# A change to a kernel

A Trainium2 kernel in raw Bass. Each change is traced through the code before it is run; then its result is given, and at the end why.

## The inputs

From the reference program:

~~~python
D_MODEL = 1024
BATCH = 1
SEQ = 256
DEPTH = 2
N_MIXERS = 3
CHUNK = 64
D_FF = 2816
LN_EPS = 1e-5
NORM_EPS = 1e-6
DN_ALPHA = (2 * DEPTH) ** 0.25
DN_BETA = (8 * DEPTH) ** -0.25
GLA_HEADS = 4
GLA_DK = D_MODEL // (2 * GLA_HEADS)
GLA_DV = D_MODEL // GLA_HEADS
GLA_KEY = GLA_HEADS * GLA_DK
GLA_VAL = GLA_HEADS * GLA_DV
GLA_RANK = 16
GLA_TAU = 16.0
GLA_SPLITS = (GLA_KEY, GLA_KEY, GLA_VAL, GLA_VAL, GLA_RANK)
RET_HEADS = 4
RET_DK = D_MODEL // RET_HEADS
RET_DV = 2 * D_MODEL // RET_HEADS
RET_KEY = RET_HEADS * RET_DK
RET_VAL = RET_HEADS * RET_DV
RET_SPLITS = (RET_KEY, RET_KEY, RET_VAL, RET_VAL)
ROPE_BASE = 10000.0
SSD_INNER = 2 * D_MODEL
SSD_HEADDIM = 64
SSD_HEADS = SSD_INNER // SSD_HEADDIM
SSD_GROUPS = 4
SSD_HPG = SSD_HEADS // SSD_GROUPS
SSD_STATE = 128
SSD_CONV = 4
SSD_CONV_DIM = SSD_INNER + 2 * SSD_GROUPS * SSD_STATE
SSD_SPLITS = (SSD_INNER, SSD_CONV_DIM, SSD_HEADS)
N_LAYERS_A = len(range(0, DEPTH, N_MIXERS))
DEPTH_2 = 1
HEAD_DIM = 64
def setup_inputs(seed=0):
    out = dict(first_inputs(seed))
    for name, value in second_inputs(seed + 1).items():
        if name != "x":
            out[name + "_2"] = value
    return out
def setup_inputs(seed=0):
    import zlib
    import numpy as np
    out = dict(_drawn_inputs(seed))
    spreads = {}
    factors = {'gla_b_gate': 5.616,
     'gla_norm_g': 8.0,
     'ret_norm_g': 24.624,
     'b_forget_2': 64.0,
     'ln1_b_2': 2.925,
     'ln2_b_2': 2.869}
    for name, (base, spread) in spreads.items():
        noise = np.random.default_rng([zlib.crc32(name.encode()), seed]).standard_normal(out[name].shape)
        drawn = base * np.exp(spread * noise) if base else spread * noise
        out[name] = __import__('jax').numpy.asarray(drawn.astype(out[name].dtype))
    for name, factor in factors.items():
        out[name] = (out[name] * factor).astype(out[name].dtype)
    return out
~~~

## The kernel

This version passes the check below. Parts that the changes do not touch are left out, as marked.

~~~python
from contextlib import ExitStack
import concourse.bass as bass
import numpy as np
from concourse import mybir
F32 = mybir.dt.float32
F32R = mybir.dt.float32r
U32 = mybir.dt.uint32
ALU = mybir.AluOpType
ACT = mybir.ActivationFunctionType
AX_X = mybir.AxisListType.X
P = 128
D = 1024
TOK = 256
TB = TOK // P
KC = D // P
# ... lines 16 to 22 left out
GLA_HEADS, GLA_DK, GLA_DV, GLA_RANK, GLA_TAU = 4, 128, 256, 16, 16.0
# ... lines 24 to 52 left out
def build(nc, io):
    ctx = ExitStack()
    with ctx:
        def sb(name, shape, dt=F32, where=ctx):
            return where.enter_context(nc.sbuf_tensor(name, shape, dt))
# ... lines 58 to 68 left out
        g_bg = sb("gla_b_gate", [P, GLA_HEADS])
# ... lines 70 to 75 left out
        x_hi, x_lo = x_both[:, :, 0, :], x_both[:, :, 1, :]
# ... lines 77 to 82 left out
        bank = ctx.enter_context(nc.psum_tensor("psum", [P, 8, NCOL], F32))
# ... lines 84 to 93 left out
        with ExitStack() as ph:
            g_qT = sb("gla_qT", [P, GLA_HEADS, TOK], F32, ph)
            g_kT = sb("gla_kT", [P, GLA_HEADS, TOK], F32, ph)
            g_v = sb("gla_v", [P, TB, D], F32, ph)
            g_r = sb("gla_r", [P, TB, D], F32, ph)
            g_z = sb("gla_z", [P, GLA_HEADS, TOK], F32, ph)
            g_t = sb("gla_t", [P, GLA_HEADS, TOK], F32, ph)
            g_cum = sb("gla_cum", [P, GLA_HEADS, TOK], F32, ph)
            g_up = sb("gla_exp_cum", [P, GLA_HEADS, TOK], F32, ph)
            g_dn = sb("gla_exp_minus_cum", [P, GLA_HEADS, TOK], F32, ph)
            g_end = sb("gla_exp_to_end", [P, GLA_HEADS, TOK], F32, ph)
            g_kend = sb("gla_k_end", [P, TB, GLA_HEADS * GLA_DK], F32, ph)
            g_s = sb("gla_scores", [P, TB, GLA_HEADS, P], F32, ph)
            g_state = sb("gla_state", [P, 3, GLA_HEADS, GLA_DV], F32, ph)
            g_tail = sb("gla_w_low", [P, KC, P], F32, ph)
            g_tail_hi = sb("gla_w_low_hi", [P, KC, P], F32R, ph)
# ... lines 110 to 116 stand in the diff
            chunk_mask = g_cst[:, TOK:TOK + GLA_HEADS * P]
        with ExitStack() as ph:
            r_qk = sb("ret_qkT", [P, 2, KC, TOK], F32, ph)
            r_v = sb("ret_v", [P, TB, 2 * D], F32, ph)
            r_g = sb("ret_g", [P, TB, 2 * D], F32, ph)
            r_rot = sb("ret_rot", [P, 2, 2, 2, TOK], F32, ph)
# ... lines 123 to 174 left out
        turned, turned_hi, operand_ready = sem("turned"), sem("turned_hi"), sem("operand_ready")
# ... lines 176 to 178 left out
        dve_step, pool_step, act_step = sem("dve_step"), sem("pool_step"), sem("act_step")
        out_stored = sem("out_stored")
        gla_loaded, ret_loaded, att_loaded = sem("gla_loaded"), sem("ret_loaded"), sem("att_loaded")
# ... lines 182 to 186 left out
        upd_ready, state_ready, gla_o = sem("upd_ready"), sem("state_ready"), sem("gla_o")
        ss_ready, gate_ready, mixed = sem("ss_ready"), sem("gate_ready"), sem("mixed")
# ... lines 189 to 191 left out
        unit_copied = sem("unit_copied")
# ... lines 193 to 205 left out
        pairs = [work[:, 0:2, :], work[:, 2:4, :]]
        quarter_pair = [pairs[0], pairs[0], pairs[1], pairs[0]]
        ret_hi = lambda c: r_hi2[:, c:c + 2, :] if c < KC else x_hi[:, c - KC:c - KC + 2, :]
        block_acc = lambda tb: acc[:, 2 * tb:2 * tb + 2, :]
# ... lines 210 to 216 left out
        order = ["ln1", "gla", "ln2", "ln3", "ln4", "ret", "ln5", "ln6", "mrg", "ln7"]
        turns, at = {"x": 0}, KC // 2
        for what in order:
            turns[what] = at
# ... lines 221 to 227 left out
        sig_of = lambda half, b: sig[3 if (half, b) == (1, 2) else b]
# ... lines 229 to 231 left out
        def _(sp):
            sp.dma_start(xn[:, 0, :], io["x"][0]).then_inc(x_loaded[0], 16)
            for n in range(RING):
                if n == 2:
                    sp.dma_start(xn[:, 1, :], io["x"][1]).then_inc(x_loaded[1], 16)
                sp.dma_start(raw[:, n, :], io["weights"][n]).then_inc(weight_loaded[n], 16)
            rounds = (N_TILES - RING) // RING
            with sp.Fori(0, rounds) as i:
                for n in range(RING, 2 * RING):
                    src = io["weights"][bass.ds(sp.snap(i * RING + n), 1)].rearrange("a p n -> (a p) n")
                    sp.wait_ge(lo_split, i * RING + (n - RING + 1))
                    sp.dma_start(raw[:, n % RING, :], src).then_inc(weight_loaded[n % RING], 16)
            for n in range(RING * (rounds + 1), N_TILES):
                sp.wait_ge(lo_split, n - RING + 1)
                sp.dma_start(raw[:, n % RING, :], io["weights"][n]).then_inc(weight_loaded[n % RING], 16)
            for tb in range(TB):
                for b in range(2):
                    cols = slice(b * NCOL, (b + 1) * NCOL)
                    sp.wait_ge(xn_ready, 4 * 7 + 2 * tb + b + 1)
                    sp.dma_start(io["out"][tb][:, cols], xn[:, tb, cols]).then_inc(out_stored, 16)
            sp.wait_ge(out_stored, 16 * 2 * TB)
        @block.gpsimd
        def _(pool):
# ... lines 255 to 260 left out
            def inverse_root(out, var, scale, eps, n):
                powers[0] += 1
                pool.wait_ge(var_ready, powers[0])
                link(nc.gpsimd.tensor_scalar(out, var, scale, eps, ALU.mult, ALU.add))
                nc.gpsimd.tensor_tensor(out, out, minus_half[:, 0:n], ALU.pow).then_inc(rstd_ready, 1)
            link(nc.gpsimd.memset(minus_half[:, :], -0.5))
            def split_lo_piece(n, ln):
                s = slot_of(n)
                pool.wait_ge(piece_hi, ln)
                nc.gpsimd.tensor_tensor(w_lo[:, s, 0:POOL_COLS], raw[:, s, 0:POOL_COLS], w_hi[:, s, 0:POOL_COLS].bitcast(F32),
                                        ALU.subtract).then_inc(piece_split, 1)
            def load_rows(ln):
                for j in range(2):
                    pool.dma_start(ln_rows[:, j, :], io["ln_rows"][2 * (ln - 1) + j:2 * (ln - 1) + j + 1, :]
                                   .to_broadcast([P, D])).then_inc(rows_loaded, 16)
            def residual(tb, alpha):
                nc.gpsimd.tensor_scalar(resid[:, tb, :], xn[:, tb, :], alpha, 0.0, ALU.mult, ALU.add).then_inc(resid_ready, 1)
            def layer_norm(ln):
                for tb in range(TB):
                    inverse_root(ln_rstd[:, tb:tb + 1], variance[:, tb:tb + 1], 1.0, LN_EPS, 1)
                    if ln < 8 and tb == 0:
                        pool.wait_ge(xn_ready, 4 * (ln - 1) + 2)
                        split_lo_piece(LAYER_STARTS[ln] + 1, ln)
                if ln < 8:
                    pool.wait_ge(xn_ready, 4 * ln)
                    for tb in range(TB):
                        residual(tb, ALPHA if ln < 6 else ALPHA_2)
                    load_rows(ln + 1)
            for tb in range(TB):
                pool.wait_ge(x_loaded[tb], 16)
                residual(tb, ALPHA)
# ... lines 292 to 310 stand in the diff
            layer_norm(4)
            for u in range(4):
                for j in range(2):
                    pool.wait_ge(rot_ready, 2 * u + j + 1)
                    head = 2 * (u % 2) + j
                    qk = r_qk[:, u // 2, 2 * head:2 * head + 2, :]
                    by_cos, by_sin = r_rot[:, j, 0], r_rot[:, j, 1]
                    nc.gpsimd.tensor_tensor(qk[:, 0, :], by_cos[:, 0, :], by_sin[:, 1, :], ALU.subtract)
                    nc.gpsimd.tensor_tensor(qk[:, 1, :], by_sin[:, 0, :], by_cos[:, 1, :], ALU.add).then_inc(rope_done, 1)
            pool.wait_ge(ret_loaded, 32)
            def head_gain(h):
                pool.wait_ge(unit_copied, 3 + h)
                for tb in range(TB):
                    cols = slice(h * RET_DV, (h + 1) * RET_DV)
                    last = nc.gpsimd.tensor_tensor(r_g[:, tb, cols], r_g[:, tb, cols], r_gain, ALU.mult)
                last.then_inc(gate_ready, 1)
# ... lines 327 to 334 left out
            for br in range(2):
                for g, (tb, heads) in enumerate(groups):
                    pool.wait_ge(weight_ready, 3 * br + g + 1)
                    for h in heads:
                        p = a_p[:, h, block_cols(tb)]
                        last = nc.gpsimd.tensor_scalar(p, p, a_sum[:, tb, h:h + 1], 0.0, ALU.mult, ALU.add)
# ... lines 341 to 344 left out
        def _(act):
# ... lines 346 to 350 left out
            def split_hi(n, i=0, first_piece=False):
# ... lines 352 to 357 left out
                if first_piece:
                    nc.scalar.activation(w_hi[:, s, 0:POOL_COLS], raw[:, s, 0:POOL_COLS], ACT.Copy).then_inc(piece_hi, 1)
                whole = slice(POOL_COLS if first_piece else 0, 2 * D)
                nc.scalar.activation(w_hi[:, s, whole], raw[:, s, whole], ACT.Copy).then_inc(hi_split, 1)
            def turn_hi(what, hi, banks, swap=0):
                for b in banks:
                    act.wait_ge(turned, turns[what] + b + 1)
                    nc.scalar.activation(hi[:, 2 * b:2 * b + 2, :], two(work[:, (b + swap) % 4, :]), ACT.Copy).then_inc(turned_hi, 1)
            def rows_hi(what, tb, banks):
                for b in range(2):
                    act.wait_ge(turned, turns[what] + 2 * tb + b + 1)
                    nc.scalar.activation(x_hi[:, 4 * b:4 * b + 4, tb * P:(tb + 1) * P],
                                         banks[:, b, :].rearrange("p (c t) -> p c t", c=4),
                                         ACT.Copy).then_inc(turned_hi, 1)
            def layer_norm(ln, end):
                for tb in range(TB):
                    act.wait_ge(mean_ready, 2 * (ln - 1) + tb + 1)
                    link(nc.scalar.activation(squares[:, :], xn[:, tb, :], ACT.Square, bias=scaled_mean[:, tb:tb + 1],
                                              scale=D ** -0.5, accum_out=variance[:, tb:tb + 1]))
                    act.sem_inc(var_ready, 1)
                    if ln == 8:
                        continue
                    if tb == 0 and ln != 2:
                        split_hi(end)
                    if tb == 0 and ln == 2:
# ... lines 383 to 385 left out
                    rows_hi(f"ln{ln}", tb, block_acc(tb))
                    if tb == 0 and ln != 2:
                        split_hi(end + 1, first_piece=True)
            def ffn(n0, f):
# ... lines 390 to 393 left out
                def hidden_hi(j, slot, src, i=0):
                    nc.scalar.activation(hid_hi[:, 2 * slot:2 * slot + 2, :], src, ACT.Copy).then_inc(hid_hi_done, 1)
# ... lines 396 to 408 left out
                def summed_step(j, i=0):
# ... lines 410 to 414 left out
                    for at, banks in halves_of(j):
                        nc.scalar.activation(gate_up[:, at:at + 2, :], against_lo(banks), ACT.Copy).then_inc(against_lo_copied, 1)
# ... lines 417 to 427 left out
            def unit(n, u, out, func=ACT.Copy, scale=1.0):
# ... lines 429 to 431 left out
                ins = nc.scalar.activation(out, src, func, scale=scale)
                ins.then_inc(pair_free[u % 2], 1)
                split_hi(n + 4)
            act.dma_start(ident, io["constants"][:, 0, :]).then_inc(ident_loaded, 16)
            rows_hi("x", 0, block_acc(0))
            split_hi(0)
            split_hi(1)
            rows_hi("x", 1, block_acc(1))
            split_hi(2)
            ffn(N_FFN0, 0)
# ... lines 442 to 448 stand in the diff
            nc.scalar.activation(g_tail_hi[:, :, :], g_tail[:, :, :], ACT.Copy).then_inc(tail_hi_done, 1)
            unit(n, 0, g_v[:, :, 0:512])
            act.wait_ge(low_ready, 1)
            nc.scalar.activation(g_low[:, :], acc[0:GLA_RANK, 0, 0:TOK], ACT.Copy).then_inc(low_copied, 1)
            flat = lambda t: t.rearrange("p h t -> p (h t)")
# ... lines 454 to 457 left out
            unit(n + 4, 2, as_pair(g_qT[:, :, :]), scale=GLA_DK ** -0.5)
            act.wait_ge(cum_ready, 1)
            nc.scalar.activation(g_up[:, :, :], g_cum[:, :, :], ACT.Exp, scale=1.0 / GLA_TAU)
            nc.scalar.activation(g_dn[:, :, :], g_cum[:, :, :], ACT.Exp, scale=-1.0 / GLA_TAU)
            nc.scalar.activation(g_end[:, :, :], g_end[:, :, :], ACT.Exp, scale=1.0 / GLA_TAU).then_inc(exp_ready, 1)
            unit(n + 6, 3, as_pair(g_kT[:, :, :]))
            split_hi(n + 11)
# ... lines 465 to 476 stand in the diff
                act.sem_inc(var_ready, 1)
            act.wait_ge(weights_used, n + 10)
            nc.scalar.activation(g_r[:, :, 0:512], pairs[0], ACT.Silu).then_inc(pair_free[0], 1)
            gate_copied(4)
            split_hi(n + 12)
            split_hi(n + 13)
            square_sums(0)
            act.wait_ge(weights_used, n + 12)
# ... lines 485 to 493 stand in the diff
            ffn(N_FFN1, 1)
            layer_norm(3, N_FFN2)
            ffn(N_FFN2, 2)
            act.dma_start(r_cst[:, :], io["ret_constants"]).then_inc(ret_loaded, 16)
            layer_norm(4, N_RET)
# ... lines 499 to 506 left out
            act.dma_start(r_gain, io["ret_gain"].to_broadcast([P, RET_DV])).then_inc(ret_loaded, 16)
# ... lines 508 to 510 left out
            def quarter_hi(h):
                for b in range(2):
                    act.wait_ge(turned, turns["ret"] + 2 * h + b + 1)
                    nc.scalar.activation(ret_hi(4 * h + 2 * b), two(quarter_pair[h][:, b, :]), ACT.Copy).then_inc(turned_hi, 1)
            for u in range(8, 12):
# ... lines 516 to 521 left out
                act.sem_inc(unit_copied, 1)
# ... lines 523 to 531 left out
            act.dma_start(a_tail[:, :, :], io["att_w_small"]).then_inc(att_loaded, 16)
            act.dma_start(a_cst[:, :, :], io["att_constants"]).then_inc(att_loaded, 16)
            act.dma_start(a_bf[:, :], io["b_forget"].to_broadcast([P, HEADS])).then_inc(att_loaded, 16)
            layer_norm(6, N_SEC)
            n = N_SEC
            def part(u, out, scale=1.0, mid=None):
                split_hi(n + 2 * u + 3)
                if mid:
                    mid()
                act.wait_ge(weights_used, n + 2 * u + 2)
                nc.scalar.activation(out, pairs[u % 2], ACT.Copy, scale=scale).then_inc(pair_free[u % 2], 1)
# ... lines 543 to 548 left out
            def copy_sums():
                act.wait_ge(cum_f, 1)
                nc.scalar.activation(a_c[:, :, :], acc[:, 1, 0:TB * HEADS].rearrange("p (t h) -> p t h", t=TB), ACT.Copy)
                nc.scalar.activation(a_cT[:, :], acc[0:HEADS, 0, 0:TOK], ACT.Copy, scale=-1.0).then_inc(cT_copied, 1)
            def softmax_exp(br, g):
                tb, heads = groups[g]
                act.wait_ge(max_ready, 3 * br + g + 1)
                for h in heads:
# ... lines 557 to 559 left out
            def pt_copy(br, heads):
                for h in heads:
                    act.wait_ge(p_turned, 8 * br + h + 1)
                    nc.scalar.activation(a_pt[:, h, :], acc[:, h % 4, 0:CAUSAL], ACT.Copy).then_inc(pt_act, 1)
            def out_hi(br):
                act.wait_ge(o_ready, br + 1)
                nc.scalar.activation(as_pair(a_oh[:, 4 * br:4 * br + 4, :]), acc[:, 0:2, :], ACT.Copy).then_inc(o_hi_done, 1)
            def stick_ln(r):
# ... lines 568 to 570 left out
                link(nc.scalar.activation(a_pt[:, rows, :], a_pt[:, rows, :], ACT.Exp, scale=-1.0))
# ... lines 572 to 576 left out
            def gate(j):
                kind, half, b = merge[j]
# ... lines 579 to 587 left out
            nc.scalar.activation(a_tail_hi[:, :, :], a_tail[:, :, :], ACT.Copy).then_inc(tail_hi_done, 1)
# ... lines 589 to 592 left out
            nc.scalar.activation(a_ki[0:rows, :], acc[0:rows, 0, 0:TOK], ACT.Copy).then_inc(small_copied, 1)
            def copy_small():
                act.wait_ge(small_turned, 1)
                nc.scalar.activation(a_wf[:, :, :], acc[:, 1, 0:64].rearrange("p (t c) -> p t c", t=TB)[:, :, 0:24],
                                     ACT.Copy).then_inc(wf_copied, 1)
# ... lines 598 to 659 left out
            turn_hi("mrg", x_hi, range(2), swap=2)
            split_hi(n + 42)
            turn_hi("mrg", x_hi, range(2, 4), swap=2)
# ... lines 663 to 668 left out
            def hidden2_hi(slot, src):
                nc.scalar.activation(hid_hi[:, 4 * slot:4 * slot + 4, :].rearrange("p (a b) t -> p a (b t)", a=2), src,
                                     ACT.Copy).then_inc(hid_hi_done, 1)
            def ff2_step(s, i=0):
# ... lines 673 to 677 left out
                for at, banks in wide_halves(s):
                    nc.scalar.activation(gate_up[:, at:at + 2, :], against_lo(banks), ACT.Copy).then_inc(against_lo_copied, 1)
# ... lines 680 to 694 left out
        def _(dve):
# ... lines 696 to 702 left out
            def split_lo(n, i=0):
# ... lines 704 to 707 left out
                nc.vector.tensor_tensor(w_lo[:, s, :], raw[:, s, :], w_hi[:, s, :].bitcast(F32),
                                        ALU.subtract).then_inc(lo_split, 1)
            def turn_lo(what, hi, lo, banks, swap=0):
                for b in banks:
                    dve.wait_ge(turned_hi, turns[what] + b + 1)
                    pair = lambda t: t[:, 2 * b:2 * b + 2, :]
                    nc.vector.tensor_tensor(pair(lo), two(work[:, (b + swap) % 4, :]), pair(hi).bitcast(F32),
                                            ALU.subtract).then_inc(operand_ready, 1)
            def rows_lo(what, tb, banks, which=(0, 1)):
                for b in which:
                    dve.wait_ge(turned_hi, turns[what] + 2 * tb + b + 1)
                    part = lambda t: t[:, 4 * b:4 * b + 4, tb * P:(tb + 1) * P]
                    nc.vector.tensor_tensor(part(x_lo), banks[:, b, :].rearrange("p (c t) -> p c t", c=4),
                                            part(x_hi).bitcast(F32), ALU.subtract).then_inc(operand_ready, 1)
            def layer_norm(ln, end, scale):
# ... lines 723 to 728 stand in the diff
                            dve.wait_ge(weights_used, end)
                        else:
                            dve.wait_ge(acc_ready, 3 * (ln - 1) + 2 * tb + b + 1)
                        evacuated = nc.vector.scalar_tensor_tensor(
                            out=xn[:, tb, cols], in0=acc[:, 2 * tb + b, :], scalar=scale, in1=resid[:, tb, cols],
                            op0=ALU.mult, op1=ALU.add, accum_out=row_sum[:, 2 * tb + b:2 * tb + b + 1])
                    link(evacuated)
                    sums = [row_sum[:, 2 * tb + b:2 * tb + b + 1] for b in range(2)]
                    nc.vector.tensor_scalar(scaled_mean[:, tb:tb + 1], sums[0], sums[1], -D ** -1.5,
                                            ALU.add, ALU.mult).then_inc(mean_ready, 1)
                    link(nc.vector.tensor_scalar(minus_mean[:, tb:tb + 1], sums[0], sums[1], -1.0 / D, ALU.add, ALU.mult))
                    halves = [slice(b * NCOL, (b + 1) * NCOL) for b in range(2)]
                    def centre(cols):
                        link(nc.vector.scalar_tensor_tensor(
                            out=resid[:, tb, cols], in0=xn[:, tb, cols], scalar=minus_mean[:, tb:tb + 1],
                            in1=ln_rows[:, 0, cols], op0=ALU.add, op1=ALU.mult))
                    def normalise(cols):
# ... lines 746 to 752 stand in the diff
                    centre(halves[0] if apart else slice(0, D))
                    if ln < 8 and tb == 1:
                        dve.wait_ge(hi_split, end + 2)
                        split_lo_rest(slice(POOL_COLS, POOL_COLS + NCOL))
                    count[0] += 1
                    dve.wait_ge(rstd_ready, count[0])
                    normalise(halves[0])
                    if ln < 8 and tb == 1:
                        dve.wait_ge(piece_split, ln)
                        split_lo_rest(slice(POOL_COLS + NCOL, TILE)).then_inc(lo_split, 1)
                    if apart:
                        centre(halves[1])
                    normalise(halves[1])
                    if ln < 8:
                        if tb == 0 and ln != 2:
                            split_lo(end)
# ... lines 769 to 775 stand in the diff
                def hidden(j, up, i=0):
                    dve.wait_ge(silu_done, i * 3 + j + 1)
                    nc.vector.tensor_tensor(hid[:, 0:2, :], silu_g[:, :, :], up, ALU.mult).then_inc(hid_done, 1)
                def hidden_lo(j, slot, src, i=0):
                    dve.wait_ge(hid_hi_done, i * 3 + j + 1)
                    nc.vector.tensor_tensor(hid_lo[:, 2 * slot:2 * slot + 2, :], src,
                                            hid_hi[:, 2 * slot:2 * slot + 2, :].bitcast(F32),
                                            ALU.subtract).then_inc(hid_ready, 1)
# ... lines 784 to 795 left out
                def summed_step(j, i=0):
# ... lines 797 to 800 left out
                    for part, (at, banks) in enumerate(halves_of(j)):
                        dve.wait_ge(against_lo_copied, i * 6 + 2 * summed_before(f, j) + part + 1)
                        nc.vector.tensor_tensor(gate_up[:, at:at + 2, :], against_hi(banks), gate_up[:, at:at + 2, :],
# ... lines 804 to 815 left out
            rows_lo("x", 0, block_acc(0))
            split_lo(0)
            split_lo(1)
            rows_lo("x", 1, block_acc(1))
# ... lines 820 to 823 left out
            def tail_lo(lo, whole, hi, count):
                dve.wait_ge(tail_hi_done, count)
                nc.vector.tensor_tensor(lo[:, :, :], whole[:, :, :], hi[:, :, :].bitcast(F32), ALU.subtract).then_inc(tail_ready, 1)
            dve.wait_ge(gla_loaded, 16 * 5)
# ... lines 828 to 833 left out
            for h in range(GLA_HEADS):
# ... lines 835 to 837 left out
            nc.vector.scalar_tensor_tensor(out=g_t[:, :, :], in0=g_z[:, :, :], scalar=-1.0, in1=g_z[:, :, :],
                                           op0=ALU.mult, op1=ALU.min).then_inc(naz_ready, 1)
            split_lo(n + 6)
            dve.wait_ge(ln1p_ready, 1)
            link(nc.vector.scalar_tensor_tensor(out=g_z[:, :, :], in0=g_z[:, :, :], scalar=0.0, in1=g_t[:, :, :],
                                                op0=ALU.min, op1=ALU.subtract))
            for h in range(GLA_HEADS):
                last = nc.vector.tensor_tensor_scan(g_cum[:, h, :], chunk_keep, g_z[:, h, :], 0.0, ALU.mult, ALU.add)
            link(last)
            cum_c = g_cum[:, :, :].rearrange("p h (c t) -> p (h c) t", t=CHUNK)
            nc.vector.tensor_tensor(g_end[:, :, :].rearrange("p h (c t) -> p (h c) t", t=CHUNK),
                                    cum_c[:, :, CHUNK - 1:CHUNK].to_broadcast([P, 16, CHUNK]), cum_c,
                                    ALU.subtract).then_inc(cum_ready, 1)
# ... lines 851 to 855 left out
            nc.vector.tensor_tensor(g_qT[:, :, :], g_qT[:, :, :], g_up[:, :, :], ALU.mult)
            nc.vector.tensor_tensor(g_end[:, :, :], g_kT[:, :, :], g_end[:, :, :], ALU.mult)
            nc.vector.tensor_tensor(g_dn[:, :, :], g_kT[:, :, :], g_dn[:, :, :], ALU.mult).then_inc(dec_ready, 1)
# ... lines 859 to 865 left out
            def state(c):
                dve.wait_ge(upd_ready, c + 1)
                src = (block_acc(1) if c == 0 else pairs[0]).rearrange("p a (b v) -> p (a b) v", b=2)
                if c == 0:
                    nc.vector.tensor_copy(g_state[:, 0], src).then_inc(state_ready, 1)
                    return
                dve.wait_ge(state_ready, c)
                for h in range(GLA_HEADS):
                    end = c * CHUNK + CHUNK - 1
                    last = nc.vector.scalar_tensor_tensor(out=g_state[:, c, h, :], in0=g_state[:, c - 1, h, :],
                                                          scalar=g_up[:, h, end:end + 1], in1=src[:, h, :],
                                                          op0=ALU.mult, op1=ALU.add)
                last.then_inc(state_ready, 1)
# ... lines 879 to 900 stand in the diff
            ffn(N_FFN1, 1)
            layer_norm(3, N_FFN2, 0.5)
            ffn(N_FFN2, 2)
            layer_norm(4, N_RET, 0.5)
            n = N_RET
# ... lines 906 to 908 left out
            for u in range(4):
# ... lines 910 to 912 left out
                for j in range(2):
# ... lines 914 to 916 left out
                    nc.vector.tensor_tensor(r_rot[:, j, 0], src, cos.rearrange("p (b t) -> p b t", b=1)
                                            .to_broadcast([P, 2, TOK]), ALU.mult)
                    last = nc.vector.tensor_tensor(r_rot[:, j, 1], src, sin.rearrange("p (b t) -> p b t", b=1)
                                                   .to_broadcast([P, 2, TOK]), ALU.mult)
# ... lines 921 to 924 left out
            for u in range(5, 8):
# ... lines 926 to 928 left out
                if u == 5:
                    for h in range(RET_HEADS):
                        dve.wait_ge(rs_ready, h + 1)
                        nc.vector.tensor_tensor(r_s[:, h, :], acc[:, h, 0:CAUSAL], decay[:, h, :],
                                                ALU.mult).then_inc(rs_decayed, 1)
# ... lines 934 to 942 left out
            def normed_output(tb):
                count[0] += 1
                dve.wait_ge(rstd_ready, count[0])
                for h in range(RET_HEADS):
                    i = 4 * tb + h
                    cols = slice(h * RET_DV, (h + 1) * RET_DV)
                    last = nc.vector.tensor_scalar(r_o[:, tb, cols], acc[:, h, :], mv[:, i, 0:1], rstd[:, i:i + 1],
                                                   ALU.subtract, ALU.mult)
# ... lines 951 to 957 stand in the diff
                for b in range(2):
                    c = 4 * h + 2 * b
                    dve.wait_ge(turned_hi, turns["ret"] + 2 * h + b + 1)
                    nc.vector.tensor_tensor(r_lo[:, c:c + 2, :], two(quarter_pair[h][:, b, :]), ret_hi(c).bitcast(F32),
                                            ALU.subtract).then_inc(operand_ready, 1)
# ... lines 963 to 991 left out
            def index_scores(p):
# ... lines 993 to 997 left out
                for b in range(2):
                    for i in range(per):
                        h = first + 2 * i + b
                        src = relu[:, p % 2, b * NCOL + i * width:b * NCOL + (i + 1) * width]
                        if h == 0:
                            link(nc.vector.tensor_scalar(score, src, a_wf[:, tb, h:h + 1], None, ALU.mult))
                        else:
                            link(nc.vector.scalar_tensor_tensor(out=score, in0=src, scalar=a_wf[:, tb, h:h + 1],
                                                                in1=score, op0=ALU.mult, op1=ALU.add))
# ... lines 1007 to 1012 left out
            def logits(br, g):
                tb, heads = groups[g]
                cols, width = block_cols(tb), TOK if tb else P
                if br == 0:
                    for h in heads:
                        last = nc.vector.scalar_tensor_tensor(
                            out=a_p[:, h, cols], in0=negdist[:, cols], scalar=2.0 ** -(h + 1), in1=a_sc[:, 0, cols],
                            op0=ALU.mult, op1=ALU.add)
                    link(last)
                dve.wait_ge(logits_ready, 3 * br + g + 1)
                for h in heads:
                    b, i = h % 2, (h - heads[0]) // 2
                    src = acc[:, 2 * ((g + br) % 2) + b, i * width:(i + 1) * width]
                    last = nc.vector.tensor_tensor_reduce(
                        out=a_p[:, h, cols], in0=src, in1=a_p[:, h, cols] if br == 0 else causal[:, cols],
                        scale=1.0, scalar=-3.4e38, op0=ALU.add, op1=ALU.max, accum_out=a_max[:, 0, tb, h:h + 1])
                link(last)
                hs = slice(heads[0], heads[-1] + 1)
                if br == 0:
                    nc.vector.tensor_scalar(a_max[:, 1, tb, hs], a_max[:, 0, tb, hs], -1.0, None, ALU.mult).then_inc(max_ready, 1)
# ... lines 1033 to 1035 left out
                nc.vector.tensor_tensor(a_max[:, 1, tb, hs], a_c[:, tb, hs], a_max[:, 0, tb, hs], ALU.subtract).then_inc(max_ready, 1)
            def inverse_sums(br, g):
                tb, heads = groups[g]
                dve.wait_ge(exp_done, 3 * br + g + 1)
                hs = slice(heads[0], heads[-1] + 1)
# ... lines 1041 to 1045 left out
            def out_lo(br):
                dve.wait_ge(o_hi_done, br + 1)
                part = lambda t: as_pair(t[:, 4 * br:4 * br + 4, :])
                nc.vector.tensor_tensor(part(a_ol), acc[:, 0:2, :], part(a_oh).bitcast(F32), ALU.subtract).then_inc(o_done, 1)
            strict4 = strict.rearrange("p (h c) -> p h c", h=1).to_broadcast([P, 4, CAUSAL])
            z = acc[:, 0:4, 0:CAUSAL]
            def stick_logs(r):
# ... lines 1053 to 1057 left out
                nc.vector.tensor_tensor(a_pt[:, rows, :], a_pt[:, rows, :], strict4, ALU.mult).then_inc(sb_l, 1)
# ... lines 1059 to 1062 left out
            def stick_mask(r):
                dve.wait_ge(sb_exp, r + 1)
                rows = slice(4 * r, 4 * r + 4)
                nc.vector.tensor_tensor(a_p[:, rows, :], a_p[:, rows, :], strict4, ALU.mult).then_inc(sb_a, 1)
            def gate_product(j):
                kind, half, b = merge[j]
                u = SEC_UNITS + j
                dve.wait_ge(weights_used, merge_tile[j] + 1)
                dve.wait_ge(sig_done, 1 + [m for m in merge if m[0] == "gate"].index(("gate", half, b)))
# ... lines 1072 to 1085 left out
            nc.vector.scalar_tensor_tensor(out=a_lf[:, 1], in0=a_lf[:, 0], scalar=-1.0, in1=a_lf[:, 0],
                                           op0=ALU.mult, op1=ALU.min).then_inc(lf_in, 1)
            split_lo(n + 6)
            dve.wait_ge(lf_ln, 1)
            nc.vector.scalar_tensor_tensor(out=a_lf[:, 2], in0=a_lf[:, 0], scalar=0.0, in1=a_lf[:, 1],
                                           op0=ALU.min, op1=ALU.subtract).then_inc(lf_ready, 1)
# ... lines 1092 to 1177 left out
            def square(j, up, i=0):
                dve.wait_ge(silu_done, i * 3 + j + 1)
                nc.vector.tensor_tensor(as_pair(hid[:, :, :]), as_pair(hid[:, :, :]), up, ALU.mult).then_inc(hid_done, 1)
            def summed_square(s, i=0):
                for part, (at, banks) in enumerate(wide_halves(s)):
                    dve.wait_ge(against_lo_copied, i * 6 + 2 * (summed_before(4, 1) + s - 1) + part + 1)
# ... lines 1184 to 1188 left out
                nc.vector.scalar_tensor_tensor(out=hid[:, :, :], in0=gate_up[:, :, :], scalar=0.0, in1=gate_up[:, :, :],
                                               op0=ALU.max, op1=ALU.mult).then_inc(hid_done, 1)
            def hidden2_lo(j, slot, src, i=0):
                dve.wait_ge(hid_hi_done, i * 3 + j + 1)
                part = lambda t: as_pair(t[:, 4 * slot:4 * slot + 4, :])
                nc.vector.tensor_tensor(part(hid_lo), src, part(hid_hi).bitcast(F32), ALU.subtract).then_inc(hid_ready, 1)
# ... lines 1195 to 1213 left out
        def _(pe):
# ... lines 1215 to 1223 left out
            def turn_rows(what, src, tb, banks, ready, value):
                def turn_bank(b):
# ... lines 1226 to 1229 left out
                    ins.then_inc(turned, 1)
# ... lines 1231 to 1233 left out
            def first_unit(n, out, what, turn_second):
                for tb in range(TB):
                    t = slice(tb * P, (tb + 1) * P)
                    for s in range(2):
                        slot = slot_of(n + s)
                        chunks = [(4 * s + k, slice(k * NCOL, (k + 1) * NCOL)) for k in range(4)]
                        def hi_by_hi():
                            pe.wait_ge(hi_split, n + s + 1)
                            pe.wait_ge(turned_hi, turns[what] + 2 * tb + s + 1)
# ... lines 1243 to 1245 left out
                        def lo_by_hi(last):
                            pe.wait_ge(operand_ready, turns[what] + 2 * tb + s + 1)
# ... lines 1248 to 1325 left out
            def down(n, h_hi, h_lo, chunks, first, final, i=0, ready=None):
                slot = slot_of(n)
                pe.wait_ge(lo_split, i + (n + 1))
                for k, c in enumerate(chunks):
                    if ready is not None:
                        pe.wait_ge(operand_ready, ready + c // 2 + 1)
# ... lines 1332 to 1364 left out
            def turn_hidden(j, cols, banks):
                pe.wait_ge(hid_done, j + 1)
                src = hid[:, :, :].rearrange("p c t -> p (c t)")
                for c in range(cols // P):
                    for tb in range(TB):
                        at = (c % 2) * TOK + tb * P
                        ins = nc.tensor.transpose(banks[:, c // 2, at:at + P], src[:, tb * cols + c * P:tb * cols + (c + 1) * P], ident)
# ... lines 1372 to 1402 left out
            for turn_bank in turn_rows("x", xn, 0, block_acc(0), x_loaded[0], lambda b: 16):
# ... lines 1404 to 1406 left out
            first_unit(N_FFN0, pairs[0], "x", turn_rows("x", xn, 1, block_acc(1), x_loaded[1], lambda b: 16))
# ... lines 1408 to 1411 left out
            for c in range(KC):
                last = three(acc[:, 0, 0:TOK], g_tail_hi[:, c, :], g_tail_lo[:, c, :], x_hi[:, c, :], x_lo[:, c, :],
                             c == 0, c == KC - 1)
            last.then_inc(low_ready, 1)
            def gate_logits():
                pe.wait_ge(low_copied, 1)
                for h in range(GLA_HEADS):
# ... lines 1419 to 1421 left out
            def chunk_scores():
                pe.wait_ge(dec_ready, 1)
                for tb in range(TB):
                    for h in range(GLA_HEADS):
                        last = nc.tensor.transpose(acc[:, 3 * tb, h * P:(h + 1) * P], g_end[:, h, tb * P:(tb + 1) * P], ident)
                    last.then_inc(kend_turned, 1)
                for tb in range(TB):
                    t = slice(tb * P, (tb + 1) * P)
                    for h in range(GLA_HEADS):
# ... lines 1431 to 1433 left out
            def update(c, out):
                rows, tb = slice((c % 2) * CHUNK, (c % 2 + 1) * CHUNK), c // 2
                for h in range(GLA_HEADS):
                    last = mm(out[:, h // 2, (h % 2) * GLA_DV:(h % 2 + 1) * GLA_DV],
                              g_kend[rows, tb, h * GLA_DK:(h + 1) * GLA_DK], g_v[rows, tb, h * GLA_DV:(h + 1) * GLA_DV],
                              start=(h % 2 == 0), stop=True, skip_group_check=True)
                last.then_inc(upd_ready, 1)
            def gla_out(tb, h):
                return acc[:, 2 * tb + h // 2, (h % 2) * GLA_DV:(h % 2 + 1) * GLA_DV]
            def within_chunks(tb):
                for h in range(GLA_HEADS):
                    mm(gla_out(tb, h), g_s[:, tb, h, :], g_v[:, tb, h * GLA_DV:(h + 1) * GLA_DV],
                       start=(h % 2 == 0), stop=False, skip_group_check=True)
            def from_state(c):
                rows, tb = slice((c % 2) * CHUNK, (c % 2 + 1) * CHUNK), c // 2
                pe.wait_ge(state_ready, c)
# ... lines 1450 to 1461 stand in the diff
                pe.wait_ge(pair_free[u % 2], u // 2)
                (features_unit if u < 4 else tokens_unit)(n + 2 * u, pairs[u % 2], between=between)
            pe.wait_ge(kend_copied, TB)
            pe.wait_ge(gs_masked, TB)
            update(0, block_acc(1))
# ... lines 1467 to 1477 stand in the diff
                         [(x_hi, x_lo, c) for c in range(4, 8)], final=2)
            normed_unit(N_FFN1, pairs[0], 2)
            ffn(N_FFN1, 1)
            normed_unit(N_FFN2, pairs[0], 3)
            ffn(N_FFN2, 2)
# ... lines 1483 to 1504 left out
            def turn_quarter(h):
                pe.wait_ge(mixed, TB + h + 1)
                for c in range(4):
# ... lines 1508 to 1511 left out
                    if c % 2:
                        ins.then_inc(turned, 1)
# ... lines 1514 to 1525 left out
            def ret_product(j):
                c = 2 * j
                at = c % KC
                down(N_RET_OUT + j, r_hi2 if c < KC else x_hi, r_lo[:, c - at:c - at + KC, :], range(at, at + 2), j == 0, False,
                     ready=turns["ret"] + (c - at) // 2)
            pe.wait_ge(operand_ready, turns["ret"] + 2)
# ... lines 1532 to 1537 left out
            pe.wait_ge(operand_ready, turns["ret"] + 4)
# ... lines 1539 to 1541 left out
            block_product(N_RET_OUT + 5, operand_ready, lambda tb, s: turns["ret"] + 6 + s,
                          [(x_hi, r_lo[:, KC:2 * KC, :], c) for c in range(2, 8)], final=5)
# ... lines 1544 to 1552 left out
            def small():
                pe.wait_ge(tail_ready, 2)
                for c in range(KC):
                    last = three(acc[:, 0, 0:TOK], a_tail_hi[:, c, :], a_tail_lo[:, c, :], x_hi[:, c, :], x_lo[:, c, :],
# ... lines 1557 to 1587 left out
            def key_sums(g):
                tb, heads = groups[g]
# ... lines 1590 to 1595 left out
            def logits(br, g):
                tb, heads = groups[g]
# ... lines 1598 to 1646 left out
            def merge_unit(j, between={}):
                kind, half, b = merge[j]
# ... lines 1649 to 1665 left out
            def turn_merged(half):
                pe.wait_ge(merged_ready, half + 1)
                for c in range(4 * half, 4 * half + 4):
# ... lines 1669 to 1671 left out
                    if c % 2:
                        ins.then_inc(turned, 1)
# ... lines 1674 to 1752 left out
def _column_tiles(w):
    return [w[r:r + 512].reshape(4, P, NCOL).transpose(1, 0, 2).reshape(P, TILE) for r in (0, 512)]
def _row_tiles(w):
    return [w[r:r + 256].reshape(2, P, D).transpose(1, 0, 2).reshape(P, TILE) for r in range(0, w.shape[0], 256)]
def _weight_stream(a):
# ... lines 1758 to 1776 left out
    gate = lambda half, b: units(w, [at["gates"] + b * D + half * NCOL])
    branch = lambda half, b: _column_tiles(np.concatenate([a["w_branch_2"][0, b][:, half * NCOL:(half + 1) * NCOL]] * 2))[:1]
# ... lines 1779 to 1790 left out
def _constants():
# ... lines 1792 to 1797 left out
    gla = np.concatenate([keep] + [same] * GLA_HEADS, 1).astype(f)
# ... lines 1799 to 1808 left out
    before = np.concatenate([i[:, None] < t[None, :], i[:, None] < i[None, :]], 1)
    att = np.stack([np.where(gap >= 0, 0.0, NEG), -gap, before], 1).astype(f)
    return square, gla, ret, att
def kernel(**inputs):
# ... lines 1813 to 1816 left out
    square, gla, ret, att = _constants()
    gains = [a["ln_g"][i, j] for i in range(2) for j in range(3)] + [a["ln1_g_2"][0], a["ln2_g_2"][0]]
    shifts = [a["ln_b"][i, j] for i in range(2) for j in range(3)] + [a["ln1_b_2"][0], a["ln2_b_2"][0]]
    by_chunk = lambda w: w.reshape(KC, P, -1).transpose(1, 0, 2)
    arrays = {
        "weights": weights,
        "x": a["x"][0].reshape(TB, P, D),
        "constants": square,
        "ln_rows": np.stack([r for g, b in zip(gains, shifts) for r in (g, b)]),
        "gla_w_low": by_chunk(np.concatenate([a["gla_w_in"][0][:, 3 * D:]] * (P // GLA_RANK), 1)),
# ... lines 1827 to 1833 stand in the diff
        "att_constants": att,
        "b_forget": a["b_forget_2"],
    }
    nc = _bacc.Bacc("TRN2", target_bir_lowering=False, num_devices=1)
    io, data = {}, {}
    for name, v in arrays.items():
        data[f"in_{name}"] = np.ascontiguousarray(v)
        io[name] = nc.dram_tensor(f"in_{name}", v.shape, F32, kind="ExternalInput").ap()
    io["out"] = nc.dram_tensor("out_0", (TB, P, D), F32, kind="ExternalOutput").ap()
    build(nc, io)
    r = _run(nc, [data], core_ids=[0])
    return r.results[0]["out_0"].reshape(1, TOK, D)
~~~

## The check

Each version is built for the chip and then run in the instruction-level simulator with its race detector on. The run must end, and the outputs must be finite and agree with the reference within bounds. A version can fail by a data race, a semaphore race, a deadlock, NaN or inf, wrong values, a read of memory that it has not written, or a refusal by the build. The simulator fills memory that was never written with NaN and refuses most reads of bytes that still belong to an earlier tile.

## Change 1, to the kernel above

~~~diff
--- before.py
+++ after.py
@@ -110,7 +110,7 @@
             g_tail_lo = sb("gla_w_low_lo", [P, KC, P], F32R, ph)
             g_low = sb("gla_low", [GLA_RANK, TOK], F32, ph)
             g_wg = sb("gla_w_gate", [GLA_RANK, GLA_HEADS * GLA_DK], F32, ph)
-            g_gain = sb("gla_gain", [P, GLA_DV], F32, ph)
+            g_gain = sb("gla_gain", [P, 2], F32, ph)
             g_cst = sb("gla_constants", [P, TOK + GLA_HEADS * P], F32, ph)
             g_junk = sb("gla_junk", [P, GLA_DV], F32, ph)
             chunk_keep = g_cst[:, 0:TOK]
@@ -292,19 +292,7 @@
             load_rows(1)
             pool.dma_start(cst[:, 1:, :], io["constants"][:, 1:, :]).then_inc(consts_loaded, 16)
             layer_norm(1)
-            pool.wait_ge(gla_loaded, 16 * 5)
-            def gate_gain(tb, heads):
-                for h in heads:
-                    cols = slice(h * GLA_DV, (h + 1) * GLA_DV)
-                    last = nc.gpsimd.tensor_tensor(g_r[:, tb, cols], g_r[:, tb, cols], g_gain[:, :], ALU.mult)
-                last.then_inc(gate_ready, 1)
-            pool.wait_ge(unit_copied, 1)
-            for tb in range(TB):
-                gate_gain(tb, (0, 1))
             inverse_root(rstd[:, 0:4], g_ss[:, 0:4], 1.0 / GLA_DV, NORM_EPS, 4)
-            pool.wait_ge(unit_copied, 2)
-            for tb in range(TB):
-                gate_gain(tb, (2, 3))
             inverse_root(rstd[:, 4:8], g_ss[:, 4:8], 1.0 / GLA_DV, NORM_EPS, 4)
             layer_norm(2)
             layer_norm(3)
@@ -442,7 +430,7 @@
             for dst, name in ((g_tail, "gla_w_low"), (g_wg, "gla_w_gate"), (g_bg, "gla_b_gate"),
                               (g_cst, "gla_constants")):
                 act.dma_start(dst[tuple([slice(None)] * len(dst.shape))], io[name]).then_inc(gla_loaded, 16)
-            act.dma_start(g_gain[:, :], io["gla_gain"].to_broadcast([P, GLA_DV])).then_inc(gla_loaded, 16)
+            act.dma_start(g_gain[:, :], io["gla_gain"]).then_inc(gla_loaded, 16)
             layer_norm(1, N_GLA)
             n = N_GLA
             act.wait_ge(gla_loaded, 16 * 5)
@@ -465,12 +453,20 @@
             for tb in range(TB):
                 act.wait_ge(kend_turned, tb + 1)
                 nc.scalar.activation(g_kend[:, tb, :], acc[:, 3 * tb, :], ACT.Copy).then_inc(kend_copied, 1)
+            def gained_hi(tb, banks):
+                for b in range(2):
+                    act.wait_ge(turned, turns["gla"] + 2 * tb + b + 1)
+                    for half in range(2):
+                        last = nc.scalar.activation(x_hi[:, 4 * b + half:4 * b + 4:2, tb * P:(tb + 1) * P],
+                                                    banks[:, b, :].rearrange("p (c t) -> p c t", c=4)[:, half::2, :],
+                                                    ACT.Copy, scale=g_gain[:, half:half + 1])
+                    last.then_inc(turned_hi, 1)
             def gate_copied(u):
                 act.wait_ge(pair_free[u % 2], u // 2 + 1)
                 act.sem_inc(unit_copied, 1)
             def square_sums(tb):
-                act.wait_ge(gla_o, tb + 1)
                 for h in range(GLA_HEADS):
+                    act.wait_ge(gla_o, 2 * tb + h // 2 + 1)
                     src = acc[:, 2 * tb + h // 2, (h % 2) * GLA_DV:(h % 2 + 1) * GLA_DV]
                     link(nc.scalar.activation(g_junk[:, :], src, ACT.Square,
                                               accum_out=g_ss[:, 4 * tb + h:4 * tb + h + 1]))
@@ -485,9 +481,9 @@
             nc.scalar.activation(g_r[:, :, 512:1024], pairs[1], ACT.Silu).then_inc(pair_free[1], 1)
             gate_copied(5)
             split_hi(n + 14)
-            rows_hi("gla", 0, pairs[1])
+            gained_hi(0, pairs[1])
             square_sums(1)
-            rows_hi("gla", 1, pairs[0])
+            gained_hi(1, pairs[0])
             for j in range(2):
                 split_hi(N_GLA_OUT + j + 3)
             layer_norm(2, N_FFN1)
@@ -723,6 +719,7 @@
                 dve.wait_ge(rows_loaded, 32 * ln)
                 for tb in range(TB):
                     dve.wait_ge(resid_ready, 2 * (ln - 1) + tb + 1)
+                    held = ln == 2
                     for b in range(2):
                         cols = slice(b * NCOL, (b + 1) * NCOL)
                         if (tb, b) == (1, 1):
@@ -746,7 +743,9 @@
                         nc.vector.scalar_tensor_tensor(
                             out=xn[:, tb, cols], in0=resid[:, tb, cols], scalar=ln_rstd[:, tb:tb + 1],
                             in1=ln_rows[:, 1, cols], op0=ALU.mult, op1=ALU.add).then_inc(xn_ready, 1)
-                    apart = tb == 1
+                    if held and tb == 1:
+                        rows_lo("ln2", 0, block_acc(0), (1,))
+                    apart = ln < 8 and tb == 1
                     def split_lo_rest(cols):
                         s = slot_of(end + 1)
                         return nc.vector.tensor_tensor(w_lo[:, s, cols], raw[:, s, cols], w_hi[:, s, cols].bitcast(F32), ALU.subtract)
@@ -769,7 +768,8 @@
                         rows_lo(f"ln{ln}", tb, block_acc(tb), (0,))
                         if tb == 1:
                             split_lo(end + 2)
-                        rows_lo(f"ln{ln}", tb, block_acc(tb), (1,))
+                        if not held or tb == 1:
+                            rows_lo(f"ln{ln}", tb, block_acc(tb), (1,))
             count = [0]
             def ffn(n0, f):
                 j0 = f * FFN_STEPS
@@ -879,22 +879,31 @@
             def gated_output(tb):
                 count[0] += 1
                 dve.wait_ge(rstd_ready, count[0])
-                dve.wait_ge(gate_ready, TB + tb + 1)
+                dve.wait_ge(unit_copied, 2)
                 for h in range(GLA_HEADS):
                     cols = slice(h * GLA_DV, (h + 1) * GLA_DV)
                     last = nc.vector.scalar_tensor_tensor(
                         out=g_v[:, tb, cols], in0=acc[:, 2 * tb + h // 2, (h % 2) * GLA_DV:(h % 2 + 1) * GLA_DV],
                         scalar=rstd[:, 4 * tb + h:4 * tb + h + 1], in1=g_r[:, tb, cols], op0=ALU.mult, op1=ALU.mult)
                 last.then_inc(mixed, 1)
+            def gained_lo(tb, banks):
+                for b in range(2):
+                    dve.wait_ge(turned_hi, turns["gla"] + 2 * tb + b + 1)
+                    for half in range(2):
+                        part = lambda t: t[:, 4 * b + half:4 * b + 4:2, tb * P:(tb + 1) * P]
+                        last = nc.vector.scalar_tensor_tensor(
+                            out=part(x_lo), in0=banks[:, b, :].rearrange("p (c t) -> p c t", c=4)[:, half::2, :],
+                            scalar=g_gain[:, half:half + 1], in1=part(x_hi).bitcast(F32), op0=ALU.mult, op1=ALU.subtract)
+                    last.then_inc(operand_ready, 1)
             state(0)
             split_lo(n + 13)
             state(1)
             gated_output(0)
             state(2)
-            rows_lo("gla", 0, pairs[1])
+            gained_lo(0, pairs[1])
             split_lo(n + 14)
             gated_output(1)
-            rows_lo("gla", 1, pairs[0])
+            gained_lo(1, pairs[0])
             for j in range(2):
                 split_lo(N_GLA_OUT + j + 3)
             layer_norm(2, N_FFN1, 1.0)
@@ -951,7 +960,7 @@
                 link(last)
                 dve.sem_inc(ret_normed, 1)
             def gated_head(h):
-                dve.wait_ge(gate_ready, 2 * TB + h + 1)
+                dve.wait_ge(gate_ready, h + 1)
                 cols = slice(h * RET_DV, (h + 1) * RET_DV)
                 nc.vector.tensor_tensor(r_o[:, :, cols], r_o[:, :, cols], r_g[:, :, cols], ALU.mult).then_inc(mixed, 1)
             def quarter_lo(h):
@@ -1450,12 +1459,13 @@
                 for h in range(GLA_HEADS):
                     last = mm(gla_out(tb, h)[rows], g_qT[:, h, c * CHUNK:(c + 1) * CHUNK], g_state[:, c - 1, h, :],
                               start=False, stop=True, skip_group_check=True)
-                return last
+                    if c % 2 and h % 2:
+                        last.then_inc(gla_o, 1)
             def second_chunk():
                 pe.wait_ge(state_ready, 1)
                 pe.wait_ge(pair_free[0], 3)
                 update(1, pairs[0])
-                from_state(1).then_inc(gla_o, 1)
+                from_state(1)
                 within_chunks(1)
             tokens_unit(n + 2, pairs[1], between={4: gate_logits})
             for u, between in ((2, {}), (3, {}), (4, {4: chunk_scores})):
@@ -1467,11 +1477,12 @@
             within_chunks(0)
             pe.wait_ge(pair_free[1], 2)
             tokens_unit(n + 10, pairs[1], between={4: second_chunk})
+            pe.wait_ge(state_ready, 2)
+            update(2, pairs[0])
             from_state(2)
-            update(2, pairs[0])
             for turn_bank in turn_rows("gla", g_v, 0, pairs[1], mixed, lambda b: 1):
                 turn_bank()
-            from_state(3).then_inc(gla_o, 1)
+            from_state(3)
             block_product(N_GLA_OUT, operand_ready, lambda tb, s: turns["gla"] + 2 * tb + 1, [(x_hi, x_lo, c) for c in range(4)],
                          first=True, between=turn_rows("gla", g_v, 1, pairs[0], mixed, lambda b: 2))
             block_product(N_GLA_OUT + 2, operand_ready, lambda tb, s: turns["gla"] + 2 * tb + 2,
@@ -1827,7 +1838,7 @@
         "gla_w_gate": a["gla_w_gate"][0],
         "gla_b_gate": a["gla_b_gate"][0].reshape(GLA_HEADS, P).T,
         "gla_constants": gla,
-        "gla_gain": a["gla_norm_g"],
+        "gla_gain": a["gla_norm_g"][0].reshape(2, P).T,
         "ret_constants": ret,
         "ret_gain": a["ret_norm_g"],
         "att_w_small": by_chunk(small),
~~~

### Trace

1. The diff, hunk by hunk.
- `g_gain` shrinks from [128, 256] to [128, 2].
- Pool: the `gla_loaded` wait, `gate_gain`, two `unit_copied` waits and four `gate_ready` increments go.
- ACT: the `g_gain` DMA loses its broadcast.
- ACT: new `gained_hi` (writes `x_hi`, reads `pairs`, `g_gain`; `turned`, `turned_hi`); `square_sums` waits on `gla_o` per head pair.
- ACT: `rows_hi("gla")` becomes `gained_hi`.
- DVE `layer_norm`: `held`; the second `rows_lo` of ln 2, tb 0 moves later; `apart` gains `ln < 8`.
- DVE: `gated_output` waits on `unit_copied` 2; new `gained_lo`; `gated_head` count lowered.
- PE: `gla_o` increments move into `from_state`; `update(2)` moves ahead of `from_state(2)` behind `state_ready` 2.
- Host: `gla_gain` becomes `reshape(2, P).T`.

2. Gain values. A bank holds chunks c = 4b..4b+3 of the 1024 features; feature 128c + p has position (c % 2)·128 + p inside its 256-wide head. `reshape(2, P).T` gives `g_gain[p, half] = g[128·half + p]`. Slice `4b + half:4b + 4:2`: b=0 gives chunks 0,2 and 1,3; b=1 gives 4,6 and 5,7; `[:, half::2, :]` picks the matching bank columns. Gain matches feature. The lo part is `in0·gain − hi`, the residual of the same product.

3. Operands and first write of `g_gain`. Still five increments of 16 on `gla_loaded`; `act.wait_ge(gla_loaded, 16 * 5)` and `dve.wait_ge(gla_loaded, 16 * 5)` both precede the new readers. `scale` is a [128,1] fp32 SBUF pointer; `gained_lo` has one PSUM tensor input, and all operands start at partition 0. Each helper increments once per b, on the last instruction, so `turned_hi` and `operand_ready` keep their totals. The two halves write disjoint chunks.

4. `gate_ready`. The four GLA increments are gone, so `head_gain(h)` yields h+1, which `gated_head` now asks for: 1..4. `unit_copied`: `gate_copied(4)` gives 1, `gate_copied(5)` gives 2, each after a `pair_free` wait on the Silu that wrote `g_r`. `dve.wait_ge(unit_copied, 2)` therefore covers both halves of `g_r`. No cycle: the second Silu needs tile n+12 used, `split_hi(n + 12)`, `(n + 13)` come before it on ACT, and `split_lo(n + 13)`, `state(1)` precede `gated_output(0)` on DVE. Pool still waits on `var_ready` in `inverse_root`.

5. `gla_o` counts. `if c % 2 and h % 2`: c=1 gives 1 (h=1), 2 (h=3); c=2 gives none; c=3 gives 3, 4. Waits: tb=0: 1,1,2,2; tb=1: 3,3,4,4. Totals agree. At `gla_o` = 1, ACT reads `acc[:, 0]` while PE writes heads 2,3 into `acc[:, 1]`, then `within_chunks(1)` into banks 2,3. At 3, ACT reads bank 2 while PE writes bank 3. Different banks, and the Trainium skill page "PSUM — Partial Sum Buffer" states that matmuls complete in program order, so earlier writes into the bank read are done. PE's next writes to `acc` in `block_product` wait on `operand_ready`, which follows `gained_lo`. For banks 0,1 that follows `gated_output(0)`. For banks 2,3, `between` holds the turn waiting on `mixed` 2; the body is left out and unchanged.

6. Finer waits in `square_sums`: does anything lean on the old, later wait? `act.sem_inc(var_ready, 1)` comes after h=3, which waits for 2 or 4, the point of the old increments. Same coverage.

7. `update(2, pairs[0])` moved up. Who last touched `pairs[0]`? `state(1)` read `update(1)`'s result and incremented `state_ready` to 2; the new `pe.wait_ge(state_ready, 2)` closes that. `state(2)` then reads `pairs[0]` on `upd_ready` 3 while PE runs `from_state(2)` into `acc` banks 2,3 and the turn into `pairs[1]`. The next PE write to `pairs[0]` follows `from_state(3)`, which waits `state_ready` 3. The turn into `pairs[1]` waits `mixed` 1, which follows `unit_copied` 2, after the Silu read of `pairs[1]`. Accumulation flags: `update` starts groups in `work` banks only, leaving bits of `acc` alone.

8. `state(2)` reads `g_up`, `g_state[:, 1]` after `dve.wait_ge(state_ready, 2)`; unchanged. `gated_output` reads `acc` banks 0,1 on DVE after `rstd_ready`, itself after ACT's squares; no collision with ACT.

9. The held `rows_lo("ln2", 0, block_acc(0), (1,))`. Order of `operand_ready` increments for ln 2: (0,0), (0,1) held, (1,0), (1,1): same order, values turns+1..turns+4. It reads `acc[:, 1]`, the transposed rows, after `turned_hi` ≥ turns["ln2"]+2.

Deadlock question: the held increment now comes after DVE's tb=1 evacuation, which waits on `acc_ready` and `weights_used` ≥ N_FFN1. These come from the second `block_product(..., final=2)`, issued on PE before `normed_unit(N_FFN1, pairs[0], 2)`, which is where `operand_ready` of ln 2 is consumed as in `first_unit`. The evacuation of tb=1 does not depend on it. On ACT: `rows_hi("ln2", 0)` precedes the tb=1 square, and needs only `turned`. The held call sits after `mean_ready` is incremented for tb=1, so ACT continues. The lines of ACT for `tb == 0 and ln == 2` (383–385) are left out, as is the body of `normed_unit`.

Overwrite question: can PE rewrite `acc[:, 1]` before the held read? The PE's next use of `acc` banks 0,1 lies in `ffn` after the first unit, which waits `operand_ready` through turns+4, past the held increment. The turn for tb=1 writes banks 2,3. ACT's read of bank 1 is complete at the `turned_hi` wait.

The wait on `turned_hi` turns+2 now stands before `dve.wait_ge(hi_split, end + 2)`; ACT produces it without DVE work of tb=1, given `xn_ready` of tb=0, already incremented.

10. `apart = ln < 8 and tb == 1`. For ln 8, tb 1: `centre(slice(0, D))` writes all of `resid[:, 1]` under `link`, then `normalise` runs on both halves, each incrementing `xn_ready`. SP's waits 29..32 are still met. Data are the same.

11. Removed pool waits. `pool.wait_ge(gla_loaded, 80)` guarded only `g_gain`. With the `unit_copied` waits gone, pool goes from `layer_norm(1)` to `inverse_root`, writing `rstd[:, 0:4]` after `var_ready`; its earlier work touched `resid` and `ln_rows`. `head_gain` still waits `unit_copied` 3+h. `unit_copied` values 1, 2 come from one engine in order. Space: the GLA phase shrinks by about 1 KiB; phase buffers that alias later ones shift slightly, while every reader of `g_gain` finishes before `operand_ready` releases the output product.

12. Weighing. No printed line shows a broken count, an unordered access or a wrong index. The riskiest new access is ACT's read of `acc[:, 0]` at `gla_o` = 1 while PE still writes `acc[:, 1]`, closed by `act.wait_ge(gla_o, 2 * tb + h // 2 + 1)` and the bank split; next is the moved `update(2, pairs[0])`, closed by `pe.wait_ge(state_ready, 2)`. The remaining doubt sits in left-out bodies around the held `rows_lo`. The version is expected to pass.

Verdict before the run: it passes the check (chance of passing: 77 in 100).

### Result

The version passed the check. It also gave the right result on a Trainium2 chip.

## Why change 1 passed

A near version failed with a data race:

~~~text
PsumBankConflict: PSUM bank conflict (core 0): Activation READ(psum) and the earlier PE WRITE(psum) both use PSUM bank 0, partitions 64-95, and nothing orders them: the earlier instruction is PE instruction #1441 and engine Activation is only synchronized with PE instructions through #1440.
Prior Instruction I-5079 :  PE Matmult out=[dt.float32@psum_set+262400:[[4096, 64], [1, 256]]] in=[dt.float32@gla_state_set+256:[[3072, 128], [1, 256]], dt.float32@gla_qT_set+320:[[1024, 128], [1, 64]]] start_tensor_calc=False stop_tensor_calc=True tile_size=(128, 64) tile_position=(0, 64)  update:S[gla_o]++1
[cut]
~~~

From that version to this one:

~~~diff
--- before.py
+++ after.py
@@ -467,5 +467,5 @@
             def square_sums(tb):
                 for h in range(GLA_HEADS):
-                    act.wait_ge(gla_o, GLA_HEADS * tb + h + 1)
+                    act.wait_ge(gla_o, 2 * tb + h // 2 + 1)
                     src = acc[:, 2 * tb + h // 2, (h % 2) * GLA_DV:(h % 2 + 1) * GLA_DV]
                     link(nc.scalar.activation(g_junk[:, :], src, ACT.Square,
@@ -1460,5 +1460,5 @@
                     last = mm(gla_out(tb, h)[rows], g_qT[:, h, c * CHUNK:(c + 1) * CHUNK], g_state[:, c - 1, h, :],
                               start=False, stop=True, skip_group_check=True)
-                    if c % 2:
+                    if c % 2 and h % 2:
                         last.then_inc(gla_o, 1)
             def second_chunk():
~~~

The tightest place is the earlier release of `square_sums`. `gla_out` puts two heads in one bank: `acc[:, 2 * tb + h // 2, ...]`. The rule comes from the Trainium skill page "PSUM — Partial Sum Buffer": two engines on one bank × quadrant collide even on disjoint columns. The message applies the same rule.

The near version incremented `gla_o` after every head (`if c % 2:`) and waited for `GLA_HEADS * tb + h + 1`. ACT could then read head 0 while PE wrote head 1. I-5079 shows that write: offset 262400 = 64·4096 + 256 is partition 64, column 256 of bank 0, and `gla_qT` offset 320 = 256 + 64 is head 1, chunk 1. ACT was ordered only through #1440; the reader is likely the Square of head 0.

Here `if c % 2 and h % 2` increments only after the second head of a bank, giving 1, 2 for c=1 and 3, 4 for c=3. `act.wait_ge(gla_o, 2 * tb + h // 2 + 1)` asks for 1,1,2,2 and 3,3,4,4. That page states that matmuls complete in program order, so each bank's writes are done before ACT reads it. The original kernel incremented once after all four heads. The near version on a chip: not run.

The trace in hindsight. Step 5 decided it: it counted `gla_o` per bank and showed ACT and PE on different banks; step 12 ranked that access riskiest.

Step 7 is false in "`update` starts groups in `work` banks only": `update(0, block_acc(1))` starts groups in `acc` banks 2 and 3. Only updates 1 and 2 use `pairs[0]`, so the moved call is unaffected.

Step 4's "needs tile n+12 used" is off by one: the count `n + 12` covers tiles through n+11.

Step 11's last clause holds only for the tb=1 half of the second `block_product`. The tb=0 half of the output product is released from `turns["gla"] + 1`, before `gained_hi(1)` and `gained_lo(1)` read `g_gain`; this does no harm, since the product does not write `g_gain`.

Steps 5 and 9 rested on left-out bodies (`block_product`, `normed_unit`, PE's `ffn`). The clean simulator run and the right result on the chip show no deadlock or overwrite around the held `rows_lo` in those runs.

To carry over. When a semaphore increment is moved earlier so that an engine may read part of a matmul result, map each output slice to its PSUM bank × quadrant and check that the increment sits on the last matmul of that result into that bank × quadrant, or on a later matmul, not merely on the last into the columns being read.
